# A change to a kernel

A Trainium2 kernel in raw Bass. Each change is traced through the code before it is run; then its result is given, and at the end why.

## The inputs

From the reference program:

~~~python
D_MODEL = 1024
BATCH = 1
SEQ = 256
DEPTH = 2
N_META = 16
Q_BLOCK = 128
N_BRANCH = 4
BRANCH_WIDTH = 512
A_HEADS = 4
A_HEAD_DIM = 64
A_V_DIM = 2 * A_HEAD_DIM
B_HEADS = 4
B_KEY_DIM = 64
B_VAL_DIM = 128
B_GATE_RANK = 16
B_GATE_TAU = 16.0
B_CHUNK = 64
C_HEADS = 4
C_Q_RANK = 256
C_KV_RANK = 128
C_NOPE_DIM = 128
C_ROPE_DIM = 64
C_V_DIM = 128
ROPE_THETA = 10000.0
D_Q_HEADS = 8
D_KV_HEADS = 2
D_HEAD_DIM = 64
WINDOW = 128
N_BUCKETS = 32
MAX_DISTANCE = 128
N_BIAS_COLS = 2 * A_HEADS + D_Q_HEADS
D_FF = 2816
CONV_WIDTH = 3
NORM_EPS = 1e-6
NEG_INF = -1e30
IN_WIDTHS = (
    A_HEADS * 2 * A_HEAD_DIM,
    A_HEADS * 2 * A_HEAD_DIM,
    A_HEADS * A_V_DIM,
    B_HEADS * B_KEY_DIM,
    B_HEADS * B_KEY_DIM,
    B_HEADS * B_VAL_DIM,
    B_HEADS * B_VAL_DIM,
    2 * B_GATE_RANK,
    C_Q_RANK,
    C_KV_RANK,
    C_ROPE_DIM,
    D_Q_HEADS * D_HEAD_DIM,
    D_KV_HEADS * D_HEAD_DIM,
    D_KV_HEADS * D_HEAD_DIM,
    N_BRANCH * D_MODEL,
)
HEAD_DIM = 64
def setup_inputs(seed=0):
    out = dict(first_inputs(seed))
    for name, value in second_inputs(seed + 1).items():
        if name != "x":
            out[name + "_2"] = value
    return out
def setup_inputs(seed=0):
    import zlib
    import numpy as np
    out = dict(_drawn_inputs(seed))
    spreads = {}
    factors = {'mla_q_norm': 7.054,
     'mla_kv_norm': 4.128,
     'swa_sinks': 8.0,
     'ffn1_norm_2': 8.0,
     'mix_norm_2': 4.497,
     'ffn2_norm_2': 8.0,
     'ret_gn_2': 8.0,
     'final_norm_2': 2.773}
    for name, (base, spread) in spreads.items():
        noise = np.random.default_rng([zlib.crc32(name.encode()), seed]).standard_normal(out[name].shape)
        drawn = base * np.exp(spread * noise) if base else spread * noise
        out[name] = jnp.asarray(drawn.astype(out[name].dtype))
    for name, factor in factors.items():
        out[name] = (out[name] * factor).astype(out[name].dtype)
    return out
~~~

## The kernel

This version passes the check below. Parts that the changes do not touch are left out, as marked.

~~~python
import math
import numpy as np
import concourse.bass as bass
from concourse import mybir
from contextlib import ExitStack
F32 = mybir.dt.float32
F32R = mybir.dt.float32r
ACT = mybir.ActivationFunctionType
ALU = mybir.AluOpType
AX = mybir.AxisListType
DM = 1024
T1 = 272
TP = 288
QT = 96
# ... lines 15 to 59 left out
    c0, c1, c2 = {}, {}, {}
# ... lines 61 to 109 left out
    at, n = {}, 0
    for k, v in c.items():
        at[k] = (n, v.shape[1])
# ... lines 113 to 116 left out
        self.key, self.src, self.at, self.ks, self.x = key, src, at, ks, x
# ... lines 118 to 121 left out
def summed_at_once(name, stage):
    return name == "h" and (STAGES[stage + 1][0] == "conv_ffn")
class Plan:
# ... lines 125 to 158 left out
    def step(self, engine, time, name, *args):
        self.n += 1
        self.steps[engine].append((time, self.n, name, args))
    def hold(self, ring, begin, end, key):
        self.n += 1
        self.holds.setdefault(ring, []).append([begin, self.n, end, key])
# ... lines 165 to 173 left out
        for ring, key, a, b in spans:
# ... lines 175 to 181 left out
        return tile.key in self.first and k == tile.ks[0]
# ... lines 183 to 185 left out
        for c0, room in self.boundaries:
# ... lines 187 to 193 left out
        free = [(-1e9, i, None) for i in range(NSPL)]
# ... lines 195 to 214 left out
        self.buf, self.before = {}, {}
# ... lines 216 to 222 left out
        for _, _, _, key in self.holds.get("px", ()):
# ... lines 224 to 235 left out
        self.final, self.stream, at = {}, [], {}
# ... lines 237 to 247 left out
    def tiles(self, stage, name, src, at, n, nk, T, x="x", ks=None, first=0):
        ks = ks or list(range(nk))
        return [Tile((stage, name, i), src, at + i, ks, T - first, x, first) for i in range(n)]
    def split_x(self, stage, k, t, first=True):
        self.step("ac", t, "x_hi", stage, k)
        self.step("dv", t + (0.15 if first else 0.02), "x_lo", stage, k)
# ... lines 254 to 274 left out
    def squares(self, stage, k, t, name):
        if summed_at_once(name, stage):
            self.hold("sq", t, t + 0.6, (name, stage, k))
            self.step("ac", t, name + "_sq", stage, k)
            return
        if k:
            self.hold("sq", t, t + 0.6 if k < 7 else t + 1.0, (name, stage, k))
        else:
            self.hold("acc", t, t + 30, (name, stage))
        self.step("ac", t, name + "_sq", stage, k)
        if 0 < k < 7:
            self.step("gp", t + 0.1, name + "_acc", stage, k)
    def post_norm(self, stage, t):
        self.hold("pt", t - 0.02, t + 0.1, ("post", stage))
        self.step("pe", t - 0.02, "post_acc", stage)
# ... lines 290 to 300 stand in the diff
        self.out_tiles[stage] = tiles
        for t in tiles:
            n = t.key[2]
            s = t.end + (0.1 if n != 6 else -0.2)
            self.squares(stage, n, s, "y")
            self.step("ac", s, "y_out", stage, n)
# ... lines 307 to 342 left out
        for i, key in enumerate((one, two)):
# ... lines 344 to 349 left out
        c0 = self.flush()
        w, x = f"w_in{l}", "x"
        at = WIN_AT
# ... lines 353 to 376 left out
        dq, dk, dv = T("d_q"), T("d_k"), T("d_v")
# ... lines 378 to 553 left out
    def conv_ffn(self, l, stage):
        c0 = self.flush()
        up = self.tiles(stage, "up", f"ffn_up{l}", 0, 2 * NFF, 8, T1, first=IN_FROM[stage])
# ... lines 557 to 563 left out
        self.first.update(t.key for t in self.dense([pairs[1][1], pairs[2][0], pairs[2][1]], True))
# ... lines 565 to 572 left out
        for j, (g, v) in enumerate(pairs):
            s = g.end
            for i, t in enumerate((g, v)):
                s0, key, early = s, (stage, j, i), t in first
# ... lines 577 to 596 left out
        c0 = self.flush()
        up = self.tiles(stage, "up", f"{which}_in{l}", 0, 2 * NFF, 8, T2)
# ... lines 599 to 622 left out
    def residual(self, stage, tiles, scale, after=0):
# ... lines 624 to 637 left out
    def hybrid(self, stage):
        c0 = self.flush()
        t = self.tiles(stage, "hyb", "hyb_in", 0, 28, 8, T2)
        rq, rk, rv, rg, dq, dk, dv = (t[4 * i:4 * i + 4] for i in range(7))
# ... lines 642 to 653 left out
        for i, (q, kind, scale) in enumerate((q, kind, scale) for p in range(4) for q, kind, scale in (
                (dq[p], "dq", 0.125), (dk[p], "dk", 1.0), (rq[p], "rq", 1.0), (rk[p], "rk", 0.125))):
# ... lines 656 to 675 left out
        for p in range(4):
# ... lines 677 to 715 left out
            self.hold("pd", s + 1.3, s + 1.6, ("ret_var", p))
            self.step("pe", s + 1.3, "ret_var", p)
            self.hold("tb", s + 1.5, s + 2.0, ("ret_rs", p))
# ... lines 719 to 725 left out
    def stick(self, stage):
        c0 = self.flush()
# ... lines 728 to 731 left out
        self.dense([q[7], k[7], v[5], v[6], v[7]])
        self.flush()
        out = self.tiles(stage, "sb_out", "sb_out", 0, 8, 8, T2, "y")
        self.dense(out[:4], True)
        self.dense(out[4:])
        self.flush()
        self.late.add(c0 + 2)
        for i in range(4):
            self.step("dv", c0 + (0.72, 1.75, 2.2, 2.75)[i], "zero_queries", stage, i)
        for p in range(8):
            for i, (q_, kind) in enumerate(((q[p], "sq"), (k[p], "sk"))):
                self.step("dv", q_.end + 0.1, "sb_copy", q_, kind, p)
            key = ("sv", p)
            self.hold("tb", v[p].end, v[p].end + 0.9, key)
            self.hold("pt", v[p].end + 0.7, v[p].end + 1.0, key)
            self.step("dv", v[p].end + 0.1, "sv_out", v[p], p)
# ... lines 748 to 750 left out
        for h in range(16):
            key = ("stick", h)
            s = self.fit(max(s, k[h // 2].end + 0.5), ("s2", key, 0, 1.9), ("wb", key, 0.3, 3.6), ("wc", key, 1.3, 3.0),
# ... lines 754 to 791 left out
STAGES = [("mixer", 0, "mix_pre", "mix_post"), ("conv_ffn", 0, "ffn_pre", "ffn_post"),
# ... lines 793 to 804 left out
def entering(stage):
    if stage < 4:
        return slice(IN_FROM[stage], T1), slice(IN_FROM[stage], T1)
    return slice(T1 - T2, T1), slice(0, T2)
def h_ready(stage, k):
    return ("h", stage, k) if stage < 5 else ("res", stage - 1, k)
# ... lines 811 to 844 left out
        self.sems, self.total, self.at, self.seen = {}, {}, {}, {}
    def up(self, name, *events, by=1):
        if name not in self.sems:
            self.sems[name] = self.ctx.enter_context(self.nc.semaphore("s_" + name))
            self.total[name] = 0
        self.total[name] += by
        for e in events:
            self.at[e] = name, self.total[name]
        return self.sems[name], by
    def ahead(self, engine, *events):
        if self.counted is None:
            return
        best = {}
        for e in events:
            if e is not None:
                name, value = self.counted[e]
                if self.seen.get((engine, name), 0) < value:
                    best[name] = max(value, best.get(name, 0))
        for name, value in best.items():
            self.seen[engine, name] = value
            if name not in self.sems:
                self.sems[name] = self.ctx.enter_context(self.nc.semaphore("s_" + name))
                self.total[name] = 0
            yield self.sems[name], value
def flat_bytes(shape):
    return int(np.prod(shape[1:])) * 4
class Memory:
    def __init__(self, nc, ctx, io, gains_at, gains_n):
        self.nc, self.io, self.gains_at = nc, io, gains_at
        c0, c1, c2 = constants()
# ... lines 875 to 881 left out
        self.xh, self.xl = sb("xh", [128, 8, T1], F32R), sb("xl", [128, 8, T1], F32R)
        self.h, self.u8 = sb("h", [128, 8, T1]), sb("u8", [128, 8, T1])
# ... lines 884 to 886 left out
            "sq": [sb(f"sq{i}", [128, T1]) for i in range(3)],
            "acc": [sb(f"acc{i}", [128, T1]) for i in range(2)],
# ... lines 889 to 979 left out
    def gain(self, k, l):
        a, n, w = self.gains_at[k]
        return self.G[:, a + l * w:a + (l + 1) * w]
class Engine:
    name = None
    def __init__(self, e, m, tally, plan):
        self.e, self.m, self.p, self.up, self.tally = e, m, plan, tally.up, tally
    def ahead(self, *events):
        return self.tally.ahead(self.name, *events)
    def buf(self, ring, key):
        return self.m.ring[ring][self.p.buf[ring, key]]
    def gains(self):
        for s in self.ahead(("gains",)):
            self.e.wait_ge(*s)
    def free(self, ring, key):
        old = self.p.before[ring, key]
        return None if old is None else ("free", ring, old)
# ... lines 997 to 1047 left out
    m, src, at = engine.m, engine.buf("pd", ("o", kind, l, h)), leaving(MIXER_STAGE[l])
    src = src[:, 0:T1 - at.start]
# ... lines 1050 to 1058 left out
        (a, n), (_, at) = CHUNKS[ch], chunk_place(ch)
# ... lines 1060 to 1080 left out
def x_unused(plan, stage):
    return [] if stage == 0 else [("used", plan.final[stage - 1, "z" if STAGES[stage - 1][0] == "conv_ffn" else "x"])]
# ... lines 1083 to 1085 left out
        key = (stage, n % NFF, n // NFF)
        return engine.buf("tb", key + ("x",)), ("conv_in",) + key
    return engine.buf("pd", t.key), ("dense", t.key)
ROWS = (slice(0, 64), slice(64, 128))
class Tensor(Engine):
# ... lines 1091 to 1110 left out
        m, stage, at = self.m, tile.key[0], tile.span
# ... lines 1112 to 1126 left out
    def block(self, c, j):
# ... lines 1128 to 1131 left out
        hi, lo = (w[self.p.split_buf[c]][:, j * 128:(j + 1) * 128] for w in (m.whi, m.wlo))
        xh, xl, high, low = self.moving(tile, k)
        for s in self.ahead(("hi", c), high, self.free("pd", tile.key) if begin else None):
            e.wait_ge(*s)
        e.matmul(out, hi, xh, start=begin, stop=False)
# ... lines 1137 to 1146 left out
        last = e.matmul(out, lo, xh, start=False, stop=end)
# ... lines 1148 to 1151 left out
            events.append(("early", tile.key[0], k))
        if events:
            last.then_inc(*self.up("pe_dense", *events))
    def block_low(self, c, j):
# ... lines 1156 to 1161 left out
        last = e.matmul(out, hi, xl, start=False, stop=False)
# ... lines 1163 to 1177 left out
        e, m, (_, at) = self.e, self.m, entering(stage)
# ... lines 1179 to 1183 left out
        e, m, (_, at), key = self.e, self.m, entering(stage), ("h", stage - 1, k)
# ... lines 1185 to 1190 left out
        e, m, (_, at) = self.e, self.m, entering(stage)
# ... lines 1192 to 1196 left out
    def sum_tokens(self, stage):
        e, m, key, last = self.e, self.m, ("h", stage - 1), ("h", stage - 1, 7)
# ... lines 1199 to 1216 left out
        e, m, at = self.e, self.m, leaving(stage)
# ... lines 1218 to 1222 left out
        e, m, at = self.e, self.m, leaving(stage)
# ... lines 1224 to 1228 left out
    def v_turn(self, l, t, i):
        e, m = self.e, self.m
        key = ("v", l, i)
# ... lines 1232 to 1234 left out
        for g in range(3):
# ... lines 1236 to 1239 left out
            last = e.transpose(out[0:n, 128 * g:128 * g + 128], x[:, a:a + n], m.c0("ident"))
# ... lines 1241 to 1248 left out
    def two_scores(self, kind, l, p, part):
        e, m = self.e, self.m
        stage = MIXER_STAGE[l]
        Q, K = (m.AQ, m.AK[:, p, :]) if kind == "a" else (m.DQ, m.DK)
# ... lines 1253 to 1256 left out
        for (r, t), out in zip(SCORE_PARTS[part], score_banks(self, kind, l, p, part)):
            last = e.matmul(out[0:QT, 0:T1], Q[ROWS[r], p, QT * t:QT * t + QT], K[ROWS[r], :], start=True, stop=True)
        last.then_inc(*self.up("pe_scores", ("scores", kind, l, p, part)))
    def c_scores(self, l, h):
        e, m = self.e, self.m
        key = ("c", l, h)
        out = self.buf("ps", key)
        stage = MIXER_STAGE[l]
# ... lines 1265 to 1267 left out
        for t in range(3):
            q = slice(QT * t, QT * t + QT)
            e.matmul(out[0:QT, t, 0:T1], m.QN[:, h, q], m.KN[:, h, :], start=True, stop=False)
            last = e.matmul(out[0:QT, t, 0:T1], m.QP[:, h, q], m.KP, start=False, stop=True)
        last.then_inc(*self.up("pe_scores", ("scores", key)))
    def turn(self, key, i):
# ... lines 1274 to 1278 left out
        for n, b in enumerate(range(5 * i, 5 + 4 * i)):
            j, t = b // 3, b % 3
            last = e.transpose(out[0:QT, QT * n:QT * n + QT], P[0:QT, t, QT * j:QT * j + QT], m.c0("ident")[0:QT, 0:QT])
        done = [("free", weights_ring(key), from_)] if i else []
        last.then_inc(*self.up("pe_turn", ("turn", key, i), *done))
    def weigh(self, kind, l, h):
        e, m = self.e, self.m
        key = (kind, l, h)
# ... lines 1287 to 1289 left out
        V = (m.AV if kind == "a" else m.CV)[0:QT, :, 128 * h:128 * h + 128]
# ... lines 1291 to 1293 left out
        for j in range(3):
            a = 3 * QT * j + (first if kind == "c" else TP - T1)
            last = e.matmul(out[:, 0:n], V[:, j, :], PT[0:QT, a:a + n], start=j == 0, stop=j == 2)
        last.then_inc(*self.up("pe_weigh", ("weigh",) + key, ("free", "PT", key)))
    def weigh_two(self, l, i):
# ... lines 1299 to 1304 left out
        for j in range(3):
            a = 3 * QT * j + TP - T1
            for rows, key in zip(ROWS, keys):
                last = e.matmul(out[rows, 0:n], m.DV[0:QT, j, rows], self.buf("PT", key)[0:QT, a:a + n],
# ... lines 1309 to 1312 left out
        key = ("head", kind, l, h)
# ... lines 1314 to 1323 left out
    def b_turn(self, l, g):
        e, m = self.e, self.m
        key = ("b_turn", l, g)
# ... lines 1327 to 1329 left out
        for c in range(4):
            last = e.transpose(out[0:n, 128 * c:128 * c + 128], m.KB[:, c, a:a + n], m.c0("ident"))
        last.then_inc(*self.up("pe_turn", key))
    def b_state(self, l, n):
        e, m = self.e, self.m
        key = ("b_state", l, n)
# ... lines 1336 to 1339 left out
        for d in range(2):
# ... lines 1341 to 1345 left out
            for q in range(2):
                c = 2 * d + q
                for r in range(2):
                    last = e.matmul(out[64 * r:64 * r + 64, 128 * c:128 * c + 128],
# ... lines 1350 to 1354 left out
    def b_scores(self, l, g):
        e, m = self.e, self.m
        key = ("b", l, g)
# ... lines 1358 to 1360 left out
        for ch in GROUP_CHUNKS[g]:
            (a, n), (_, at) = CHUNKS[ch], chunk_place(ch)
            for c in range(4):
                for r in range(2):
                    rows = slice(64 * r, 64 * r + 64)
                    last = e.matmul(out[at, r, 64 * c:64 * c + n], m.KI[rows, c, a:a + n], m.QD[rows, c, a:a + n],
                                    start=True, stop=True)
        last.then_inc(*self.up("pe_scores", ("scores", key)))
    def b_weigh(self, l, g):
        e, m = self.e, self.m
        P = self.buf("P", ("b", l, g))
# ... lines 1372 to 1388 left out
        for i in range(max(len(part) for part in halves)):
            for part, out in zip(halves, outs):
                if i < len(part):
                    o, w, x = part[i]
                    last = e.matmul(out[:, o], w, x, start=i == 0, stop=True, skip_group_check=True)
        last.then_inc(*self.up("pe_weigh", ("b_weigh", l, g), ("free", "P", ("b", l, g))))
# ... lines 1395 to 1416 left out
        key = ("rope", kind, q)
# ... lines 1418 to 1422 left out
    def turn_values(self, key, ready):
# ... lines 1424 to 1427 left out
        for i in range(2):
            last = e.transpose(out[:, 128 * i:128 * i + 128], x[:, 128 * i:128 * i + 128], m.c0("ident"))
        last.then_inc(*self.up("pe_turn", ("turn",) + key, ("free", "tb", key)))
# ... lines 1431 to 1434 left out
    def pair_scores(self, kind, p):
# ... lines 1436 to 1438 left out
        Q, K = (m.LQ, m.LK) if kind == "dil" else (m.RQ, m.RK)
        for s in self.ahead(*[("rope", n, p) for n in names], *[self.free("s2", key) for key in keys]):
            e.wait_ge(*s)
        for part in range(2):
            for rows, key in zip(ROWS, keys):
# ... lines 1444 to 1448 left out
                last = e.matmul(out[:, at], w, x, start=True, stop=True)
                if part:
                    last.then_inc(*self.up("pe_scores", ("scores", key)))
    def causal_turn(self, key, ready):
# ... lines 1453 to 1456 left out
        for i in range(3):
            last = e.transpose(out[:, 128 * i:128 * i + 128], P[:, 128 * i:128 * i + 128], m.c0("ident"))
        last.then_inc(*self.up("pe_turn", ("turn",) + key, ("free", "wb", key)))
    def causal_weigh(self, out, V, p, weights):
        e = self.e
        for j in range(2):
            for r, rows in enumerate(ROWS):
                c = slice((2 * p + r) * 64, (2 * p + r) * 64 + 64)
                last = e.matmul(out[rows, 128 * j:256], V[:, j, c], weights[r][:, 256 * j:256 + 128 * j],
# ... lines 1466 to 1482 left out
        e, m, key = self.e, self.m, ("ret_mean", q)
# ... lines 1484 to 1487 left out
    def ret_var(self, q):
        e, m, key = self.e, self.m, ("ret_var", q)
        for s in self.ahead(("ret_sq", q), self.free("pd", key)):
            e.wait_ge(*s)
        e.matmul(self.buf("pd", key)[:, 0:T2], m.c2("blk"), self.buf("sq", ("ret", q))[:, 0:T2],
                 start=True, stop=True).then_inc(*self.up("pe_small", key, ("free", "sq", ("ret", q))))
    def stick_scores(self, h):
        e, m, key = self.e, self.m, ("stick", h)
        out, q, k = self.buf("s2", key), m.SQ[:, h, :], m.SK[:, h // 2, :]
        for s in self.ahead(self.free("s2", key), ("sb_copy", "sq", h // 2), ("sb_copy", "sk", h // 2), ("zero_queries", h // 4)):
            e.wait_ge(*s)
        e.matmul(out[:, 0:128], q[:, 0:128], k[:, 0:128], start=True, stop=True)
        e.matmul(out[:, 128:384], q[:, 128:256], k, start=True, stop=True).then_inc(
            *self.up("pe_scores", ("scores", key)))
    def stick_turn(self, h):
        self.causal_turn(("stick", h), ("stick_exp", h))
    def stick_weigh(self, p):
# ... lines 1505 to 1509 left out
class Scalar(Engine):
    name = "ac"
    def run(self):
# ... lines 1513 to 1519 stand in the diff
            "weighed": self.weighed, "head_sq": self.head_sq, "head_rs": self.head_rs, "o_hi": self.o_hi,
            "b_soft": self.b_soft, "b_exp": self.b_exp, "b_exp_rest": self.b_exp_rest, "b_turned": self.b_turned,
            "b_first": self.b_first, "c_sq": self.c_sq, "c_rs": self.c_rs, "c_hi": self.c_hi,
# ... lines 1523 to 1528 left out
        e, m, up = self.e, self.m, self.up
        e.dma_start(m.C0, m.io["c0"]).then_inc(*up("c0", ("c0",), by=16))
        e.dma_start(m.G[:, 0:FIRST_GAINS], m.io["gains"][:, 0:FIRST_GAINS]).then_inc(*up("gain0", ("gain0",), by=16))
# ... lines 1532 to 1538 left out
    def load_gains(self):
        self.e.dma_start(self.m.G[:, FIRST_GAINS:], self.m.io["gains"][:, FIRST_GAINS:]).then_inc(
# ... lines 1541 to 1545 left out
    def hi(self, c):
# ... lines 1547 to 1550 left out
        e.activation(m.whi[i][:, 0:n], m.raw[c % NRAW][:, 0:n], ACT.Copy).then_inc(*self.up("ac_hi", ("hi", c)))
# ... lines 1552 to 1556 left out
        e.activation(dst, src, ACT.Ln, bias=self.m.c0("eps")[:, eps:eps + 1], scale=1.0 / n).then_inc(
            *self.up("ac_root", ("ln",) + done, src_free))
        for s in self.ahead(("ln",) + done):
            e.wait_ge(*s)
        e.activation(dst, dst, ACT.Exp, scale=-0.5).then_inc(*self.up("ac_root", done))
    def norm_rs(self, stage):
        _, at = entering(stage)
# ... lines 1564 to 1568 left out
    def final_u(self, stage, k):
        e, m, (src, at) = self.e, self.m, entering(stage)
        for s in self.ahead(h_ready(stage, k)):
            e.wait_ge(*s)
        e.activation(m.u8[:, k, at], m.h[:, k, src], ACT.Copy, scale=m.gain("final", 0)[:, k:k + 1]).then_inc(
            *self.up("ac_norm", ("final_u", k)))
    def final_out(self, c, half):
        e, m, stage = self.e, self.m, len(STAGES) - 1
        for s in self.ahead(("rs", stage), ("final_turn", 4 * half + 3), *x_unused(self.p, stage)):
            e.wait_ge(*s)
        e.activation(m.out[:, c, 512 * half:512 * half + 512], self.buf(("s2", "o2")[half], ("final", c, half)), ACT.Copy,
                     scale=m.rs[:, c:c + 1]).then_inc(*self.up("ac_out", ("result", c, half)))
    def x_hi(self, stage, k):
        e, m, (src, at) = self.e, self.m, entering(stage)
        g = m.gain(STAGES[stage][2], STAGES[stage][1])
        for s in self.ahead(h_ready(stage, k), *x_unused(self.p, stage)):
# ... lines 1585 to 1590 stand in the diff
            e.wait_ge(*s)
        e.activation(m.xh[:, k, at], m.u8[:, k, at], ACT.Copy).then_inc(*self.up("ac_norm", ("z_hi", stage, k)))
    def squares(self, name, stage, k, src, at, ready):
        e = self.e
        ring, key = ("sq", (name, stage, k)) if k or summed_at_once(name, stage) else ("acc", (name, stage))
# ... lines 1596 to 1598 left out
    def y_sq(self, stage, n):
        key = self.p.out_tiles[stage][n].key
        self.squares("y", stage, n, self.buf("pd", key)[:, leaving(stage)], leaving(stage), ("dense", key))
    def h_sq(self, stage, k):
        src, at = entering(stage + 1)
        self.squares("h", stage, k, self.m.h[:, k, src], at, h_ready(stage + 1, k))
    def y_out(self, stage, n):
        e, m, at = self.e, self.m, leaving(stage)
        key = self.p.out_tiles[stage][n].key
        g = m.gain(STAGES[stage][3], STAGES[stage][1])
        for s in self.ahead(("dense", key)):
            e.wait_ge(*s)
        e.activation(m.u8[:, n, at], self.buf("pd", key)[:, at], ACT.Copy, scale=g[:, n:n + 1]).then_inc(
            *self.up("ac_out", ("y", stage, n), ("free", "pd", key)))
    def post_rs(self, stage):
        at = leaving(stage)
        self.root(self.m.rs[:, at], self.buf("pt", ("post", stage))[:, at], DM, 0, [("post", stage)],
                  ("post_rs", stage), ("free", "pt", ("post", stage)))
    def copy_out(self, l, t):
        e = self.e
        dst, scale, room = projected(self.m, l, t)
        for s in self.ahead(("dense", t.key), *room):
            e.wait_ge(*s)
        e.activation(dst, self.buf("pd", t.key)[:, 0:T1], ACT.Copy, scale=scale).then_inc(
            *self.up("ac_out", ("out", t.key), ("free", "pd", t.key)))
    def v_out(self, l, t, i):
        e, key = self.e, ("v", l, i)
        for s in self.ahead(("dense", t.key), self.free("tv", key)):
            e.wait_ge(*s)
        e.activation(self.buf("tv", key)[:, 0:T1], self.buf("pd", t.key)[:, 0:T1], ACT.Copy).then_inc(
            *self.up("ac_out", ("v_out", l, i), ("free", "pd", t.key)))
    def v_turned(self, l, t, i):
        e, key = self.e, ("v", l, i)
        src = self.buf("pt", key)
# ... lines 1633 to 1638 left out
    def silu_tanh(self, l, t):
# ... lines 1640 to 1643 left out
        e.activation(self.m.u8[:, 4 + t.key[2], :], self.m.BR[:, t.key[2], :], ACT.Tanh, scale=0.5).then_inc(
# ... lines 1645 to 1650 left out
        e.activation(g, g, ACT.Tanh, scale=0.5).then_inc(*self.up("ac_gate", ("gate", l, n, t)))
    def merged_hi(self, l, t):
        e, m, at = self.e, self.m, leaving(MIXER_STAGE[l])
        for s in self.ahead(("gated_add", l, 3, t), *branch_d_done(l)):
            e.wait_ge(*s)
        e.activation(m.mh[:, t, at], m.u8[:, t, at], ACT.Copy, scale=0.5).then_inc(*self.up("ac_norm", ("m_hi", l, t)))
# ... lines 1657 to 1674 left out
        e, key = self.e, ("c", l, h)
        P, st, S = self.buf("P", key), self.buf("st", key), self.buf("ps", key)
# ... lines 1677 to 1682 left out
    def turned(self, key, i):
# ... lines 1684 to 1687 left out
        e.activation(self.buf("PT", key)[0:QT, 5 * QT * i:5 * QT * i + n], self.buf("pt", ("turn", key, i))[0:QT, 0:n],
                     ACT.Copy).then_inc(*self.up("ac_turned", ("turned", key, i), ("free", "pt", ("turn", key, i))))
    def weighed(self, kind, l, h):
        e = self.e
        dst, src, room = weighed_place(self, kind, l, h)
        for s in self.ahead(("weigh", kind, l, h), *room):
            e.wait_ge(*s)
        e.activation(dst, src, ACT.Copy).then_inc(
            *self.up("ac_out", ("weighed", kind, l, h), ("free", "pd", ("o", kind, l, h))))
    def head_sq(self, kind, l, h):
        e, key = self.e, ("head", kind, l, h)
# ... lines 1699 to 1701 left out
        e.activation(self.buf("sq", key)[:, :], self.m.OF[:, h, :], ACT.Square).then_inc(
            *self.up("ac_sq", ("head_sq", kind, l, h)))
    def head_rs(self, kind, l, h):
        key = ("head", kind, l, h)
        self.root(self.buf("tn", key)[:, 0:T1], self.buf("pd", key)[:, 0:T1], 128, 0,
                  [("head_ones", kind, l, h), self.free("tn", key)], ("head_rs", kind, l, h), ("free", "pd", key))
    def o_hi(self, kind, l, h):
        e, m = self.e, self.m
        n = O_KINDS.index(kind)
        stage = MIXER_STAGE[l]
        at = leaving(stage)
# ... lines 1713 to 1715 left out
        e.activation(m.oh[:, h, at], m.OF[:, h, at], ACT.Copy, scale=o_scale(kind, l)).then_inc(
            *self.up("ac_split", ("o_hi", kind, l, h)))
    def b_soft(self, l):
        e, m = self.e, self.m
        QD, KI = (b.rearrange("p a b -> p (a b)") for b in (m.QD, m.KI))
# ... lines 1721 to 1726 left out
        e.activation(KI, KI, ACT.Exp, scale=-1.0).then_inc(*self.up("ac_small", ("b_soft", l, 1)))
# ... lines 1728 to 1730 left out
    def b_exp(self, l):
        e, m = self.e, self.m
        QD, KI, BB = (b.rearrange("p a b -> p (a b)") for b in (m.QD, m.KI, m.KB[:, 4:8, :]))
        for s in self.ahead(("b_scan", l)):
            e.wait_ge(*s)
        e.activation(QD, BB, ACT.Exp, scale=1.0 / 16).then_inc(*self.up("ac_small", ("b_exp", l, 0)))
        e.activation(KI, BB, ACT.Exp, scale=-1.0 / 16).then_inc(*self.up("ac_small", ("b_exp", l, 1)))
# ... lines 1738 to 1747 left out
        e.activation(LA, LA, ACT.Exp, scale=-1.0 / 16).then_inc(*self.up("ac_small", ("b_exp_rest", l)))
    def b_turned(self, l, g):
        e, m, n = self.e, self.m, GROUPS[g][1]
        key = ("b_turn", l, g)
# ... lines 1752 to 1763 left out
    def c_sq(self, l, j):
        e, key = self.e, ("c", l, j)
        stage = MIXER_STAGE[l]
        for s in self.ahead(("out", (stage, "c_qa", j) if j < 2 else (stage, "c_kva", 0)), self.free("sq", key)):
            e.wait_ge(*s)
        e.activation(self.buf("sq", key)[:, :], self.m.XA[:, j, :], ACT.Square).then_inc(
            *self.up("ac_sq", ("c_sq", l, j)))
    def c_rs(self, l, i):
        key = ("c", l, i)
        self.root(self.buf("tn", key)[:, 0:T1], self.buf("pd", ("c_sum", l, i))[:, 0:T1], (256, 128)[i], 0,
                  [("c_ones", l, 1 + i), self.free("tn", key)], ("c_rs", l, i), ("free", "pd", ("c_sum", l, i)))
    def c_hi(self, l, j):
# ... lines 1776 to 1778 left out
        e.activation(m.ch[:, j, :], m.XA[:, j, :], ACT.Copy).then_inc(*self.up("ac_split", ("c_hi", l, j)))
    def c_pe_out(self, l, t, i):
        e, key = self.e, ("pe", l, i)
        for s in self.ahead(("dense", t.key), self.free("tn", key)):
            e.wait_ge(*s)
        e.activation(self.buf("tn", key)[:, 0:T1], self.buf("pd", t.key)[:, 0:T1], ACT.Copy).then_inc(
            *self.up("ac_out", ("c_pe_out", l, i), ("free", "pd", t.key)))
    def conv_mid(self, stage, l, t):
        e, m, n, at = self.e, self.m, t.key[2], hidden(stage)
        key = (stage, n % NFF, n // NFF)
        src, ready = conv_place(self, stage, t)
        for s in self.ahead(ready, self.free("tb", key)):
            e.wait_ge(*s)
        e.activation(self.buf("tb", key)[:, at], src[:, at], ACT.Identity,
                     bias=m.gain("conv_b", l)[:, n:n + 1], scale=m.gain("conv_w", l)[:, 3 * n + 1:3 * n + 2]).then_inc(
# ... lines 1794 to 1806 left out
    def act_hi(self, stage, j):
        e, m, at = self.e, self.m, hidden(stage)
        for s in self.ahead(("act", stage, j)):
            e.wait_ge(*s)
        e.activation(m.ah[:, j, at], self.buf("tb", (stage, j, 0))[:, at], ACT.Copy).then_inc(
            *self.up("ac_split", ("act_hi", stage, j)))
    def rope_out(self, t, kind, q, scale):
        e, key = self.e, ("rope", kind, q)
        for s in self.ahead(("dense", t.key), self.free("tb", key)):
            e.wait_ge(*s)
        e.activation(self.buf("tb", key)[:, 0:T2], self.buf("pd", t.key)[:, 0:T2], ACT.Copy, scale=scale).then_inc(
            *self.up("ac_out", ("rope_out", kind, q), ("free", "pd", t.key)))
    def hv_turned(self, kind, q):
        e, m, key = self.e, self.m, ("hv", kind, q)
        V = m.LV if kind == "dv" else m.RV
        for s in self.ahead(("turn",) + key):
            e.wait_ge(*s)
        e.activation(V[:, :, 128 * q:128 * q + 128], self.buf("pt", key)[:, 0:256].rearrange("p (a b) -> p a b", a=2),
                     ACT.Copy).then_inc(*self.up("ac_turned", ("hv_turned", kind, q), ("free", "pt", key)))
# ... lines 1826 to 1833 left out
        e, key = self.e, ("dil", h)
# ... lines 1835 to 1840 left out
    def causal_turned(self, key, name):
# ... lines 1842 to 1844 left out
        e.activation(self.buf("wd", key)[:, :], self.buf("pt", key)[:, 0:384], ACT.Copy).then_inc(
# ... lines 1846 to 1848 left out
    def y_hi(self, stage, k, scale):
        e, m = self.e, self.m
        src, ready = mixed_place(m, stage, k)
        for s in self.ahead(*ready):
            e.wait_ge(*s)
        e.activation(m.yh[:, k, :], src, ACT.Copy, scale=scale).then_inc(*self.up("ac_split", ("y_hi", stage, k)))
    def ret_weighed(self, q):
# ... lines 1856 to 1858 left out
        e.activation(self.m.O[:, q, :], self.buf("o2", ("ret", q))[:, 0:T2], ACT.Copy).then_inc(
            *self.up("ac_out", ("ret_weighed", q), ("free", "o2", ("ret", q))))
    def ret_sq(self, q):
# ... lines 1862 to 1864 left out
        e.activation(self.buf("sq", ("ret", q))[:, 0:T2], self.m.O[:, q, :], ACT.Square).then_inc(
            *self.up("ac_sq", ("ret_sq", q)))
    def ret_rs(self, q):
        key = ("ret_rs", q)
        self.root(self.buf("tb", key)[:, 0:T2], self.buf("pd", ("ret_var", q))[:, 0:T2], 1, 1,
                  [("ret_var", q), self.free("tb", key)], ("ret_rs", q), ("free", "pd", ("ret_var", q)))
    def stick_soft(self, h):
        e, key = self.e, ("stick", h)
        A, Z = self.buf("wb", key)[:, :], self.buf("s2", key)[:, 0:384]
# ... lines 1874 to 1879 left out
        e.activation(A, A, ACT.Exp, scale=-1.0).then_inc(*self.up("ac_small", ("stick_soft", h, 1)))
# ... lines 1881 to 1884 left out
        e, key = self.e, ("stick", h)
# ... lines 1886 to 1888 left out
            *self.up("ac_exp", ("stick_exp", h), ("free", "wc", key)))
    def stick_turned(self, h):
        self.causal_turned(("stick", h), "stick_turned")
class Vector(Engine):
# ... lines 1893 to 1899 stand in the diff
            "c_pad": self.c_pad, "zero_queries": self.zero_queries, "d_pad": self.d_pad, "lam_dots": self.lam_dots, "lam_sum": self.lam_sum,
            "two_max": self.two_max, "c_max": self.c_max, "c_zero": self.c_zero, "a_scale": self.a_scale, "a_mix": self.a_mix,
            "weights": self.weights, "turned": self.turned, "weighed": self.weighed, "head_mul": self.head_mul,
            "o_lo": self.o_lo, "b_gate_out": self.b_gate_out, "b_log": self.b_log, "b_scan": self.b_scan,
# ... lines 1904 to 1911 left out
            "sb_copy": self.sb_copy, "sv_out": self.sv_out, "sv_turned": self.sv_turned,
# ... lines 1913 to 1921 left out
    def lo(self, c):
        e, m, n = self.e, self.m, 128 * len(self.p.chunks[c])
        i = self.p.split_buf[c]
        for s in self.ahead(("hi", c), *self.p.split_free(c)):
            e.wait_ge(*s)
        e.tensor_tensor(m.wlo[i][:, 0:n], m.raw[c % NRAW][:, 0:n], m.whi[i][:, 0:n].bitcast(F32),
                        ALU.subtract).then_inc(*self.up("dv_lo", ("lo", c)))
    def x_lo(self, stage, k):
        e, m, (src, at) = self.e, self.m, entering(stage)
        g = m.gain(STAGES[stage][2], STAGES[stage][1])
        for s in self.ahead(("x_hi", stage, k), *x_unused(self.p, stage)):
            e.wait_ge(*s)
        e.scalar_tensor_tensor(m.xl[:, k, at], m.h[:, k, src], g[:, k:k + 1], m.xh[:, k, at].bitcast(F32),
                               ALU.mult, ALU.subtract).then_inc(*self.up("dv_norm", ("x_lo", stage, k)))
    def z_norm(self, stage, k):
        e, m, (src, at) = self.e, self.m, entering(stage)
        g = m.gain(STAGES[stage][2], STAGES[stage][1])
        for s in self.ahead(("rs", stage)):
            e.wait_ge(*s)
        e.scalar_tensor_tensor(m.u8[:, k, at], m.h[:, k, src], g[:, k:k + 1], m.rs[:, at], ALU.mult, ALU.mult).then_inc(
            *self.up("dv_norm", ("z", stage, k)))
    def z_hi(self, stage, k):
        e, m, (src, at) = self.e, self.m, entering(stage)
        g = m.gain(STAGES[stage][2], STAGES[stage][1])
        for s in self.ahead(("rs", stage), ("early", stage, k)):
            e.wait_ge(*s)
        e.scalar_tensor_tensor(m.xh[:, k, at], m.h[:, k, src], g[:, k:k + 1], m.rs[:, at], ALU.mult, ALU.mult).then_inc(
            *self.up("dv_norm", ("z_hi", stage, k)))
    def z_lo(self, stage, k):
        e, m, (_, at) = self.e, self.m, entering(stage)
        for s in self.ahead(("z", stage, k), ("z_hi", stage, k)):
            e.wait_ge(*s)
        e.tensor_tensor(m.xl[:, k, at], m.u8[:, k, at], m.xh[:, k, at].bitcast(F32), ALU.subtract).then_inc(
            *self.up("dv_norm", ("z_lo", stage, k)))
    def normed(self, dst, src, stage, at, scale=1.0):
# ... lines 1957 to 1959 left out
        return self.e.scalar_tensor_tensor(dst, src, scale, r, ALU.mult, ALU.mult)
    def post_mul(self, stage, k):
        e, m, at = self.e, self.m, leaving(stage)
        for s in self.ahead(("post_rs", stage), ("y", stage, k)):
# ... lines 1964 to 1969 stand in the diff
            e.wait_ge(*s)
        e.tensor_tensor(m.h[:, k, at], m.h[:, k, at], m.u8[:, k, at], ALU.add).then_inc(
            *self.up("dv_norm", ("h", stage + 1, k)))
    def copy_out(self, l, t):
# ... lines 1974 to 2015 left out
    def silu_mul(self, l, t):
# ... lines 2017 to 2019 left out
        e.scalar_tensor_tensor(R, self.m.u8[:, 4 + t.key[2], :], 1.0, R, ALU.add, ALU.mult).then_inc(
# ... lines 2021 to 2029 left out
    def gated(self, l, n, t):
# ... lines 2031 to 2035 left out
        e.scalar_tensor_tensor(g, g, 1.0, self.buf("pd", key)[:, at], ALU.add, ALU.mult).then_inc(
            *self.up("dv_out", ("gated", l, n, t), ("free", "pd", key)))
    def merged_lo(self, l, t):
# ... lines 2039 to 2041 left out
        e.scalar_tensor_tensor(m.ml[:, t, at], m.u8[:, t, at], 0.5, m.mh[:, t, at].bitcast(F32),
                               ALU.mult, ALU.subtract).then_inc(*self.up("dv_norm", ("m_lo", l, t)))
    def a_pad(self, l):
        self.e.memset(self.m.AQ[:, :, 0:TP - T1], 0.0).then_inc(*self.up("dv_small", ("a_pad", l)))
    def c_pad(self, l):
# ... lines 2047 to 2049 left out
        e.memset(m.QN[:, :, T1:TP], 0.0).then_inc(*self.up("dv_small", ("c_pad", l)))
    def c_zero(self, l):
# ... lines 2052 to 2054 left out
        e.memset(m.QP, 0.0).then_inc(*self.up("dv_small", ("c_zero", l)))
    def d_pad(self, l):
        e, m = self.e, self.m
        for s in self.ahead(*branch_b_done(l), ("scores", ("c", l, 3))):
            e.wait_ge(*s)
        for P in m.ring["PD"]:
            e.memset(P[:, :, T1:TP], 0.0)
        e.memset(m.DQ[:, :, 0:TP - T1], 0.0).then_inc(*self.up("dv_small", ("d_pad", l)))
    def zero_queries(self, stage, i):
        e, Q = self.e, self.m.SQ.rearrange("p (n r) t -> p n r t", r=2)
        for s in self.ahead(("used", self.p.final[stage - 1, "down"])):
            e.wait_ge(*s)
        for r in range(2):
            last = e.memset(Q[ROWS[1 - r], 2 * i:2 * i + 2, r, :], 0.0)
        last.then_inc(*self.up("dv_small", ("zero_queries", i)))
    def lam_dots(self, l):
        e, m = self.e, self.m
        L, v = m.gain("lam", l)[0:QT, :], m.lamv[0:QT, :]
        for i in range(2):
            e.tensor_tensor_reduce(m.OF[0:QT, i, 0:64], L[:, 128 * i:128 * i + 64], L[:, 128 * i + 64:128 * i + 128],
                                   1.0, 0.0, ALU.mult, ALU.add, v[:, i:i + 1])
        e.tensor_scalar(v[:, 8:16], m.gain("sinks", l)[0:QT, :], -1.0, None, ALU.mult).then_inc(
            *self.up("dv_small", ("lam_dots", l)))
    def lam_sum(self, l):
# ... lines 2079 to 2081 left out
        e.tensor_tensor(v[:, 4:5], v[:, 3:4], v[:, 2:3], ALU.subtract).then_inc(*self.up("dv_small", ("lam_diff", l)))
        for s in self.ahead(("lam_diff", l)):
            e.wait_ge(*s)
        e.tensor_scalar(v[:, 5:6], v[:, 4:5], -lambda_init(l), None, ALU.add).then_inc(
            *self.up("dv_small", ("lam", l)))
# ... lines 2087 to 2113 left out
    def a_scale(self, l, h):
# ... lines 2115 to 2120 left out
        e.reciprocal(s1[0:QT, 8:11], s1[0:QT, 4:7]).then_inc(*self.up("dv_small", ("a_sums", l, h)))
# ... lines 2122 to 2126 left out
        i.then_inc(*self.up("dv_small", ("a_first", l, h)))
# ... lines 2128 to 2137 left out
    def weights(self, kind, l, h):
# ... lines 2139 to 2143 left out
        if kind == "d":
            e.tensor_tensor(st[0:QT, 12:15], sums, st[0:QT, 8:11], ALU.add).then_inc(
# ... lines 2146 to 2149 left out
        e.reciprocal(st[0:QT, 4:7], sums).then_inc(*self.up("dv_small", ("sums", key)))
# ... lines 2151 to 2170 left out
    def head_mul(self, kind, l, h):
# ... lines 2172 to 2176 left out
        if kind == "b":
            i.then_inc(*self.up("dv_norm", ("head_root", l, h)))
# ... lines 2179 to 2181 left out
        i.then_inc(*self.up("dv_norm", ("head_mul", kind, l, h), ("free", "tn", key)))
    def o_lo(self, kind, l, h):
        e, m, at = self.e, self.m, leaving(MIXER_STAGE[l])
        lo, hi, o = m.ol[:, h, at], m.oh[:, h, at].bitcast(F32), m.OF[:, h, at]
# ... lines 2186 to 2192 left out
    def b_gate_out(self, l, c):
# ... lines 2194 to 2196 left out
        e.tensor_scalar(m.QD[:, c, :], self.buf("pd", key)[:, 0:T1], m.gain("gate_bias", l)[:, c:c + 1], None,
                        ALU.add).then_inc(*self.up("dv_out", ("b_gate_out", l, c), ("free", "pd", key)))
# ... lines 2199 to 2267 left out
    def b_mask(self, l, g):
        e, m, key = self.e, self.m, ("b", l, g)
        P, S = self.buf("P", key), self.buf("ps", key)
# ... lines 2271 to 2512 left out
    def sb_copy(self, t, kind, q):
# ... lines 2514 to 2567 left out
class Pool(Engine):
# ... lines 2569 to 2583 left out
    def add_square(self, name, stage, k):
        e = self.e
        at = leaving(stage) if name == "y" else entering(stage + 1)[1]
        acc, sq = self.buf("acc", (name, stage))[:, at], self.buf("sq", (name, stage, k))[:, at]
# ... lines 2588 to 2802 left out
~~~

## The check

Each version is built for the chip and then run in the instruction-level simulator with its race detector on. The run must end, and the outputs must be finite and agree with the reference within bounds. A version can fail by a data race, a semaphore race, a deadlock, NaN or inf, wrong values, a read of memory that it has not written, or a refusal by the build. The simulator fills memory that was never written with NaN and refuses most reads of bytes that still belong to an earlier tile.

## Change 1, to the kernel above

~~~diff
--- before.py
+++ after.py
@@ -290,11 +290,19 @@
         self.step("pe", t - 0.01, "post_last", stage)
         self.step("pe", t - 0.005, "fill", int(t))
         self.step("ac", t + 0.12, "post_rs", stage)
+        direct = not summed_at_once("h", stage)
+        if direct:
+            self.hold("acc", t - 0.6, t + 0.2, ("early", stage))
+            self.step("ac", t - 0.45, "x_early", stage)
+            self.step("dv", t + 0.135, "x_first", stage)
         for k in range(8):
             at = t + 0.13 + 0.1 * k
-            self.step("dv", at, "post_mul", stage, k)
-            self.step("dv", at + 0.01, "post_add", stage, k)
-            self.split_x(stage + 1, k, at + 0.1, False)
+            self.step("dv", t + 0.137 if direct and k == 1 else at, "post_mul", stage, k)
+            self.step("dv", t + 0.145 if direct and k == 1 else at + 0.01, "post_add", stage, k)
+            if direct and k == 0:
+                self.step("dv", at + 0.12, "x_lo", stage + 1, k)
+            else:
+                self.split_x(stage + 1, k, at + 0.1, False)
             self.squares(stage, k, at + 0.11, "h")
         self.norm_root(stage + 1, t + (2.62 if STAGES[stage + 1][0] == "conv_ffn" else 5.0))
     def evac_y(self, stage, tiles):
@@ -1513,7 +1521,7 @@
         steps = {
             "hi": self.hi, "table": self.table, "load_gains": self.load_gains, "gains": self.gains, "norm_rs": self.norm_rs,
             "token_rs": self.token_rs, "final_u": self.final_u, "final_out": self.final_out,
-            "x_hi": self.x_hi, "z_hi": self.z_hi, "y_sq": self.y_sq, "y_out": self.y_out, "h_sq": self.h_sq,
+            "x_hi": self.x_hi, "x_early": self.x_early, "z_hi": self.z_hi, "y_sq": self.y_sq, "y_out": self.y_out, "h_sq": self.h_sq,
             "post_rs": self.post_rs, "copy_out": self.copy_out, "v_out": self.v_out, "v_turned": self.v_turned,
             "silu_tanh": self.silu_tanh, "gate": self.gate, "merged_hi": self.merged_hi, "lam_exp": self.lam_exp,
             "two_exp": self.two_exp, "c_exp": self.c_exp, "turned": self.turned,
@@ -1585,6 +1593,13 @@
             e.wait_ge(*s)
         e.activation(m.xh[:, k, at], m.h[:, k, src], ACT.Copy, scale=g[:, k:k + 1]).then_inc(
             *self.up("ac_norm", ("x_hi", stage, k)))
+    def x_early(self, stage):
+        e, m, key, (src, at) = self.e, self.m, ("early", stage), entering(stage + 1)
+        g = m.gain(STAGES[stage + 1][2], STAGES[stage + 1][1])
+        for s in self.ahead(h_ready(stage, 0), self.free("acc", key)):
+            e.wait_ge(*s)
+        e.activation(self.buf("acc", key)[:, at], m.h[:, 0, src], ACT.Copy, scale=g[:, 0:1]).then_inc(
+            *self.up("ac_norm", ("x_early", stage)))
     def z_hi(self, stage, k):
         e, m, (_, at) = self.e, self.m, entering(stage)
         for s in self.ahead(("z", stage, k), ("early", stage, k)):
@@ -1893,7 +1908,7 @@
     name = "dv"
     def run(self):
         steps = {
-            "lo": self.lo, "gains": self.gains, "x_lo": self.x_lo, "z_hi": self.z_hi, "z_norm": self.z_norm, "z_lo": self.z_lo, "post_mul": self.post_mul,
+            "lo": self.lo, "gains": self.gains, "x_lo": self.x_lo, "x_first": self.x_first, "z_hi": self.z_hi, "z_norm": self.z_norm, "z_lo": self.z_lo, "post_mul": self.post_mul,
             "post_add": self.post_add, "copy_out": self.copy_out, "scaled_out": self.scaled_out, "gate_in": self.gate_in,
             "v_out": self.v_out, "v_turned": self.v_turned,
             "silu_in": self.silu_in, "silu_mul": self.silu_mul, "gated": self.gated, "merged_lo": self.merged_lo, "a_pad": self.a_pad,
@@ -1964,6 +1979,14 @@
             e.wait_ge(*s)
         e.tensor_tensor(m.u8[:, k, at], m.u8[:, k, at], m.rs[:, at], ALU.mult).then_inc(
             *self.up("dv_norm", ("post_mul", stage, k)))
+    def x_first(self, stage):
+        e, m, key, (src, at) = self.e, self.m, ("early", stage), entering(stage + 1)
+        g = m.gain(STAGES[stage + 1][2], STAGES[stage + 1][1])
+        for s in self.ahead(("post_mul", stage, 0), ("x_early", stage), *x_unused(self.p, stage + 1)):
+            e.wait_ge(*s)
+        e.scalar_tensor_tensor(m.xh[:, 0, at], m.u8[:, 0, src], g[:, 0:1], self.buf("acc", key)[:, at],
+                               ALU.mult, ALU.add).then_inc(
+            *self.up("dv_norm", ("x_hi", stage + 1, 0), ("free", "acc", key)))
     def post_add(self, stage, k):
         e, m, at = self.e, self.m, leaving(stage)
         for s in self.ahead(("post_mul", stage, k)):
~~~

### Trace

1. The hunks, in order.
 - Plan, `post_norm`: `direct = not summed_at_once("h", stage)`. It adds an `acc` hold `("early", stage)` over t-0.6..t+0.2, `x_early` on `ac` at t-0.45 and `x_first` on `dv` at t+0.135. When direct, `post_mul`/`post_add` for k=1 move to t+0.137/t+0.145, and `x_hi` for k=0 is dropped while `x_lo` stays at t+0.25.
 - Scalar table: adds the name `x_early`.
 - Scalar method `x_early`: reads `h[:, 0, src]`, writes an `acc` buffer, increments `ac_norm`.
 - Vector table: adds the name `x_first`.
 - Vector method `x_first`: reads `u8[:, 0, src]` and `acc`, writes `xh[:, 0, at]`, increments `dv_norm`, and publishes `("x_hi", stage + 1, 0)` and `("free", "acc", key)`.

2. Which stages are direct? `summed_at_once` is true for "h" when the next stage is `conv_ffn`. The printed `STAGES` begins mixer, conv_ffn, so stage 0 is not direct. A stage followed by anything else is direct; stage 1 is the candidate followed here. The rest of the list is left out. No index beyond those already used by `split_x(stage + 1, ...)` is introduced.

3. Values. Algebraically `x_early` gives g·h_old. `x_first` gives u8·g + g·h_old, where u8 has already been multiplied by `rs` in `post_mul`. That is g·(h_old + u8), the value the old `x_hi` took from the updated h. Fp32 rounding may differ slightly, but `x_lo` computes g·h_new minus the stored `xh`, so the low part absorbs the difference. The arithmetic closes.

4. Shapes and legality. `acc` buffers are [128, T1] F32, 272 columns. For stage+1 < 4, `src` and `at` are the same slice up to T1. From stage 4 on, `at = slice(0, T2)` and `src = slice(T1 - T2, T1)` have equal lengths. `x_first` has two SBUF tensors and a [128, 1] scalar, all starting at partition 0, and writes F32R as `z_hi` does in the same instruction form. No PSUM operand appears. Whether `leaving(stage)` covers `src` in `u8` rests on a function left out. `post_add` updates h only over `leaving(stage)` and the next stage reads `src`, which gives no sign of a mismatch.

5. Can `x_early` read h too early, or can h be overwritten beneath it? It waits on `h_ready(stage, 0)`, which for stage 1 is `("h", 1, 0)`, published by `post_add(0, 0)`. The overwrite is `post_add(1, 0)` on `dv` at t+0.14. Before it on the same queue is `x_first` at t+0.135, which waits on `("x_early", stage)`. The semaphore rises when the Scalar read completes, and the later Vector instruction stands behind that wait. This closes.

6. The `acc` slots. There are two buffers. Near t-0.6 the ("y", stage) accumulator is live; the early hold takes another. The h accumulator starts at t+0.13+0.11 = t+0.24, after the early hold's end of t+0.2. `x_early` waits on `self.free("acc", key)`, and `x_first` publishes the new free event. The ring assignment is left out, but the hold intervals themselves add no third simultaneous holder in the window t-0.6..t+0.24 unless an older h hold of 30 units overlaps. At stage 1 the preceding h is summed at once and takes an `sq` slot instead. No growth in space occurs.

7. Overwrite of `xh` and its readers. `x_first` waits on `*x_unused(self.p, stage + 1)`, as `x_hi` did. TensorE consumers that name `("x_hi", stage + 1, 0)` are redirected by `up`, which binds that event to `dv_norm`. The name `counted[e]` therefore exists although the Scalar step is gone. This closes.

8. The Vector order, with n the `dv_norm` count beforehand:
 - `post_mul(0)` at t+0.13: n+1
 - `x_first` at t+0.135: n+2, waits for n+1 and for `x_early`
 - `post_mul(1)` at t+0.137: n+3
 - `post_add(0)` at t+0.14: n+4, waits on `("post_mul", stage, 0)`, n+1
 - `post_add(1)` at t+0.145: n+5, waits on n+3
 - `x_lo(stage+1, 0)` at t+0.25
 - `post_mul(2)` only at t+0.33.
 There is no cycle: `x_first` depends on `x_early` on another queue, which needs only the previous stage's h and a free slot.

9. What does the moved `x_lo` read, and who orders it? It reads `m.h[:, k, src]` and `m.xh[:, k, at]` with k=0. Its waits are `("x_hi", stage, k)` and `x_unused`. Formerly `("x_hi", ., 0)` came from Scalar, whose `x_hi` began with `self.ahead(h_ready(stage, k), ...)`. So that wait also proved `post_add(0)` complete. Now `("x_hi", stage+1, 0)` is `dv_norm` = n+2, reached by `x_first` before `post_add(0)` has even been issued. `post_add(0)` writes h at n+4. The highest `dv_norm` value waited for so far in this list is n+3, by `post_add(1)`. No wait for n+4 stands before the read of h.

10. Does the same queue supply the order? The Trainium skill's VectorE page states that the DRAIN does not make a same-engine read-after-write safe, and that the compiler treats it as needing a semaphore. It also states that one intervening DVE op removed the stale read when measured; `post_add(1)` intervenes here. So stale bytes are unlikely and wrong values are not the expected symptom. The kernel itself waits for its own results: `post_add` on `post_mul`, `z_lo` on both `z` and `z_hi`, `lam_sum` on `lam_diff`. An order check made from semaphores finds h written at n+4 and read with only n+3 proved.

11. Could another wait cover it by transit? `h_sq(stage, 0)` on `ac` at t+0.24 waits for n+4, but its result is not awaited by `x_lo`. `x_unused` names a TensorE event from the previous stage, which cannot depend on this `post_add`. A weight-split `lo` placed between t+0.24 and t+0.25 could cover it by accident; those times are left out. Nothing printed supplies the edge.

12. Other neighbours. `x_lo` for k≥1 still waits on Scalar's `x_hi`, which waits on h. `h_sq` names `h_ready` itself. `post_add(0)` and `x_first` only read `u8`, so they do not conflict. The `x_lo` write to `xl` keeps its `x_unused` wait.

13. Weighing. The arithmetic, slots and cross-engine waits hold. The one gap is `x_lo(stage+1, 0)` reading h behind `post_add(stage, 0)` with the transitive wait lost when `x_hi` moved to Vector. It arises at the first direct stage on every schedule, unless an unseen step covers it. The forecast is a data race on `h[:, 0, :]`. The remaining doubt is whether the detector accepts Vector queue order with an instruction in between.

Verdict before the run: it fails with a data race (chance of passing: 27 in 100).

### Result

The version failed with a data race.

~~~text
RaceCondition: Single-core race (core 0)
READ(h_61) without proper synchronization with prior op WRITE(h_61) which is DVE instruction #805, but this READ is only synchronized with DVE instructions through #804.
Prior Instruction I-21530 : DVE TensorTensor out=[dt.float32@h_61_set:[[2176, 128], [1, 272]]] in=[dt.float32@h_61_set:[[2176, 128], [1, 272]], dt.float32@u8_62_set:[[2176, 128], [1, 272]]] op=AluOpType.add  update:S[s_dv_norm]++1
Current Instruction I-21533 : DVE TensorScalarPtr out=[dt.float32r@xl_60_set:[[2176, 128], [1, 272]]] in=[dt.float32@h_61_set:[[2176, 128], [1, 272]], dt.float32@G_63_set+8:[[1550, 128], [1, 1]], dt.float32@xh_59_set:[[2176, 128], [1, 272]]] op0=AluOpType.mult reverse0=False op1=AluOpType.subtract reverse1=False apply_transpose=False is_tensor_scalar_addr=False is_scalar_tensor_tensor=True is_tensor_tensor_scan=False negate_second_output=False  update:S[s_dv_norm]++1
~~~

## Trying a fix

Step 9 found this fault. #805 is `post_add` for k=0, its n+4; #804 is `post_mul` for k=1, n+3; I-21533 is the moved `x_lo`, reading `h_61`. The repair must make `x_lo` name `h_ready(stage, k)`, since `("x_hi", ...)` no longer proves it.

~~~diff
--- before.py
+++ after.py
@@ -1945,5 +1945,5 @@
         e, m, (src, at) = self.e, self.m, entering(stage)
         g = m.gain(STAGES[stage][2], STAGES[stage][1])
-        for s in self.ahead(("x_hi", stage, k), *x_unused(self.p, stage)):
+        for s in self.ahead(("x_hi", stage, k), h_ready(stage, k), *x_unused(self.p, stage)):
             e.wait_ge(*s)
         e.scalar_tensor_tensor(m.xl[:, k, at], m.h[:, k, src], g[:, k:k + 1], m.xh[:, k, at].bitcast(F32),
~~~

The added event makes `x_lo` wait for n+4, thus for #805, before it reads h. `post_add` for k=0 stands earlier on the Vector queue, so the wait cannot block its own producer. The event already exists wherever `x_hi` named it, and no buffer is added. The remaining risk is a second race in the new `acc` hold or the early `xh` write, resting on left-out ring code; this seems small. Chance of passing: 88 in 100.

The patched version passed the check.

The run confirms that `x_lo` lacked the completion wait on its h operand; the patched version was not run on a chip. The patch cures this: the wait is on the write itself. Where Scalar's `x_hi` remains, the patch names an event already implied, so no order is added. The change is kept whole. "the moved `x_lo`" is false: it stays at t+0.25, and the `x_hi` publication moved.

## Why change 1 failed

The rule is that a read of an operand that the same engine wrote needs a wait or an explicit drain that proves the write complete, directly or through another event; queue order and the Vector engine's automatic per-op DRAIN do not secure a same-engine read-after-write. It comes from the message and from the Trainium skill's VectorE page.

In the passing kernel Scalar's `x_hi` waited on `h_ready(stage, k)`, so waiting for `x_hi` also proved the add complete.

Harm on a chip is unlikely, since `post_add` 1 intervenes; not run there.

The trace in hindsight. Step 9 decided it. Its words "moved `x_lo`" are wrong, since step 1 rightly leaves `x_lo` at t+0.25. The first run settles step 11's doubt, that an unseen `lo` might cover the read, and step 13's, whether the detector accepts queue order with one instruction between. Step 4's coverage by `leaving(stage)` and step 6's ring assignment rested on left-out lines; the patched version passed with both as they were. Step 2 followed stage 1 from a partly printed `STAGES`; the 272-column accesses fit that choice.

To carry over. When an event gets a new producer, list what the old producer had waited for, and check that some wait, direct or through another event, still proves the write of each operand that the consumer reads.
